# A change to a kernel

A Trainium2 kernel in raw Bass. Each change is traced through the code before it is run; then its result is given, and at the end why.

## The inputs

From the reference program:

~~~python
D_MODEL = 1024
BATCH = 1
SEQ = 256
DEPTH = 1
D_FF = 2816
PLE_DIM = 256
HG_HEADS = 4
HG_KDIM = 128
HG_VDIM = 128
HG_FDIM = HG_HEADS * HG_KDIM
HG_WIDTH = HG_HEADS * HG_VDIM
CHUNK = 64
MLA_HEADS = 4
Q_LORA = 256
KV_LORA = 128
NOPE_DIM = 128
ROPE_DIM = 64
V_DIM = 128
QK_DIM = NOPE_DIM + ROPE_DIM
MLA_WIDTH = MLA_HEADS * V_DIM
QBLOCK = 128
ROPE_THETA = 10000.0
MIX_WIDTH = HG_WIDTH + MLA_WIDTH
IN_SIZES = (HG_FDIM, HG_FDIM, HG_WIDTH, HG_WIDTH, Q_LORA, KV_LORA, ROPE_DIM)
IN_WIDTH = sum(IN_SIZES)
EPS = 1e-6
POOL_GROUPS = 4
POOL_WINDOWS = (2, 4, 8, 16)
POOL_GROUP_W = 128
POOL_W = POOL_GROUPS * POOL_GROUP_W
POOL_OUT_GROUP_W = D_MODEL // POOL_GROUPS
ATTN_HEADS = 16
HEAD_DIM = 64
ATTN_W = ATTN_HEADS * HEAD_DIM
Q_BLOCK = 128
N_BRANCH = 2
IN_W = POOL_W + 3 * ATTN_W + ATTN_HEADS + N_BRANCH * D_MODEL
PEER_HEADS = 8
N_KEYS = 128
N_EXPERTS = N_KEYS * N_KEYS
PEER_HALF = 128
PEER_KEY_DIM = 2 * PEER_HALF
PEER_TOPK = 16
TOK_CHUNK = 128
N_MOD = 6
def setup_inputs(seed=0):
    out = dict(first_inputs(seed))
    for name, value in second_inputs(seed + 1).items():
        if name != "x":
            out[name + "_2"] = value
    return out
def setup_inputs(seed=0):
    import zlib
    import numpy as np
    out = dict(_drawn_inputs(seed))
    spreads = {}
    factors = {'ln_ffn1': 4.16,
     'ln_mix': 2.889,
     'hg_out_norm': 4.942,
     'q_a_norm': 8.0,
     'kv_a_norm': 7.815,
     'ln_ffn2': 5.098,
     'ln_ple': 64.0,
     'norm1_g_2': 4.739,
     'pool_scale_2': 6.008,
     'norm2_g_2': 31.832,
     'final_g_2': 7.905}
    for name, (base, spread) in spreads.items():
        noise = np.random.default_rng([zlib.crc32(name.encode()), seed]).standard_normal(out[name].shape)
        drawn = base * np.exp(spread * noise) if base else spread * noise
        out[name] = __import__('jax').numpy.asarray(drawn.astype(out[name].dtype))
    for name, factor in factors.items():
        out[name] = (out[name] * factor).astype(out[name].dtype)
    return out
~~~

## The kernel

This version passes the check below. Parts that the changes do not touch are left out, as marked.

~~~python
from contextlib import ExitStack
import numpy as np
import concourse.bass as bass
from concourse import mybir
P = 128
T = 256
TB = T // P
D = 1024
C = D // P
FF = 2816
FC = FF // P
FB = FF // T
# ... lines 13 to 16 left out
AD = 64
PH = 8
# ... lines 19 to 25 left out
BANKS = 4
# ... lines 27 to 36 left out
ARENA = 18608
# ... lines 38 to 55 left out
S_OUT2 = S_IN2 + N_IN2
S_PQ = S_OUT2 + 4
S_END = S_PQ + PH
# ... lines 59 to 67 left out
def on_vector(tile):
    n = tile // 2
    if weight_slot(S_IN2 + 2) <= n < weight_slot(S_OUT2 + 2):
        return True
    busy = any(weight_slot(lo) <= n < weight_slot(hi) for lo, hi in ((S_IN + 2, S_OUT + 2), (S_OUT2 + 2, S_PQ)))
# ... lines 73 to 89 left out
def row_homes():
    homes = [(buffer, None) for buffer in range(PH, SLOTS)]
    for step, n in tensor_order():
        homes.append((query_home(n), ("queried", n + 2)) if step == "query" else (homes[n][0], ("weighed", n + 1)))
# ... lines 94 to 99 stand in the diff
    return f"landed_rows{buffer}", 16 * sum(b == buffer for b, _ in HOMES[:g + 1])
def columns(widths):
    at, out = 0, {}
# ... lines 103 to 106 left out
VEC, N_VEC = columns([("ffn1", C), ("mix", C), ("ffn2", C), ("ple", C), ("final1", C), ("norm1", C),
                      ("norm2", C), ("pool_scale", C), ("hg_norm", HH), ("q_a", 2), ("kv_a", 1),
                      ("lb", 2 * HH), ("c", C), ("b_mod", 6 * C), ("b_f", 1)])
CON, N_CON = columns([("ident", P), ("swap", ROPE), ("causal", 2 * P), ("iota", TK), ("inv_freq", 1),
# ... lines 111 to 113 left out
class Chain:
# ... lines 115 to 122 left out
    def apart(self):
        self.eng.sem_inc(self.waited, 1)
# ... lines 125 to 129 left out
def program(nc, a, out):
    with ExitStack() as ctx:
        sems = {}
        def S(name):
            if name not in sems:
                sems[name] = ctx.enter_context(nc.semaphore(name))
            return sems[name]
        def sb(name, shape, dt=F32):
            return ctx.enter_context(nc.sbuf_tensor(name, shape, dt))
        ps = ctx.enter_context(nc.psum_tensor("ps", [P, 8, 512], F32))
# ... lines 140 to 143 left out
        keys = sb("keys", [P, 2 * PH, P])
        with nc.sbuf_tensor("rows_l", [P, 2 * D], F32) as rows_l:
# ... lines 146 to 149 left out
        sq = sb("sq", [P, C, T])
        ones = sb("ones", [P, P])
        zeros = sb("zeros", [P, P])
        pT = sb("pT", [P, 2, T])
        eps = sb("eps", [P, 2])
        mod = sb("mod", [P, 6 * C])
        coef = sb("coef", [P, 4 * C])
# ... lines 157 to 159 left out
        with nc.sbuf_tensor("rows_s", [P, 2 * D], F32) as rows_s:
            pass
        wf = sb("wf", [P, C, 96])
        std = sb("std", [P, 2, T])
        cos = sb("cos", [ROPE, T])
        rstd = sb("rstd", [P, 2, T])
        rinv = sb("rinv", [P, 2 * TB])
        with nc.sbuf_tensor("rows_w", [P, 4, 2 * D], F32) as rows_w:
# ... lines 168 to 170 left out
        with nc.sbuf_tensor("rows_x", [P, 2, 2 * D], F32) as rows_x:
# ... lines 172 to 174 left out
        with nc.sbuf_tensor("arena", [P, ARENA], F32) as arena:
# ... lines 176 to 185 left out
        def heads(ap, n):
            return ap.rearrange("p (h t) -> p h t", h=n)
        def V(name, j=0, n=1):
            lo = VEC[name][0] + j
            return vec[:, lo:lo + n]
# ... lines 191 to 193 left out
        ident = K("ident")
        w_q_up = small[:, slice(*SMALL["w_q_up"])].rearrange("p (k n) -> p k n", k=2)
        w_kv_up = small[:, slice(*SMALL["w_kv_up"])].rearrange("p (h n) -> p h n", h=HH)
        w_ple = small[:, slice(*SMALL["w_ple"])].rearrange("p (k n) -> p k n", k=2)
        w_pool = small[:, slice(*SMALL["w_pool"])].rearrange("p (g n) -> p g n", g=4)
        ff = carve([("gu", 2 * FC * T), ("wm", MOD_RING * SLOT), ("sum", MOD_RING * T), ("ang", 4 * T), ("pos", T)])
        wm = ff["wm"].rearrange("p (r k n) -> p r k n", r=MOD_RING, k=C)
        mod_sum = heads(ff["sum"], MOD_RING)
        ang, posi = heads(ff["ang"], 4)[0:ROPE], ff["pos"][0:ROPE].bitcast(I32)
# ... lines 203 to 207 left out
        m["pr"] = arena[:, 4096:4096 + 1536]
        hq, hk, hqf = heads(m["q"], HH), heads(m["k"], HH), heads(m["qf"], HH)
        scT = m["sc"].rearrange("p (h b t) -> p h b t", h=HH, b=TB)
        sc7 = heads(m["sc7"], HH)
        hv = m["v"].rearrange("p (b n) -> p b n", b=TB)
        hg, ho = heads(m["g"], HH), heads(m["o"], HH)
        csq, osq, ostd = sq[:, 0:3, :], sq[:, 0:HH, :], sq[:, HH:C, :]
        cq, cqn = heads(m["cq"], 3), heads(m["cqn"], 3)
        xr, rot, rt = (heads(x, HH + 1) for x in (m["xr"], m["rot"], m["prT"][:, 0:(HH + 1) * T]))
        qn, kn = heads(m["qn"], HH), heads(m["kn"], HH)
        va = m["va"].rearrange("p (b n) -> p b n", b=TB)
        mixed = sq
        s = carve([("qp", AH * T), ("kp", AH * T), ("v", TB * D), ("ga", C * T), ("gb", C * T),
                   ("pr", 1536), ("prT", 1536), ("st", 64), ("dg", 1024)])
        s["f"] = s["prT"]
        qp, kp = heads(s["qp"], AH), heads(s["kp"], AH)
        v2 = s["v"].rearrange("p (b n) -> p b n", b=TB)
        ga, gb = heads(s["ga"], C), heads(s["gb"], C)
# ... lines 226 to 230 left out
        pooled = s1[:, :, 16:16 + T]
        fl = heads(s["f"], 6)
        e = carve([("qT", 4 * T), ("rows", 6 * 2 * D), ("h2", TB * D), ("junk", D), ("wk", 3 * 256), ("oh", 2 * 256),
# ... lines 234 to 239 stand in the diff
        out_rows = h[:, :, :].rearrange("p c t -> p (c t)").rearrange("p (b n) -> p b n", b=TB)
        scores = small[:, 0:PH * 512].rearrange("p (h b n) -> p h b n", h=PH, b=TB)
        squares = scores[:, 0:4, 0, :]
        def pair(r):
            return ps[:, r, :].rearrange("p (t n) -> p t n", t=2)
# ... lines 245 to 249 left out
        def buffer(s):
            if s < 6:
                return rows_a[:, s, :]
            if s < 8:
                return ring[:, (weight_slot(S_PQ) + s - 6) % RAW, :]
# ... lines 255 to 276 left out
        def _(sp):
            def row(src, at):
                return src[at, :, :] if isinstance(at, int) else src[bass.ds(at, 1), :, :].rearrange("a p n -> p (a n)")
            def load(slot, turn=0):
                r, src = slot % RAW, row(a["w"], turn + slot)
                if slot >= RAW:
                    for t in range(2):
                        name, n = low_part(2 * (slot - RAW) + t)
                        sp.wait_ge(S(name), turn + n)
                        if not isinstance(turn, int):
                            sp.sem_inc(S("sp_waited"), 1)
# ... lines 288 to 294 left out
            def load_later(i):
# ... lines 296 to 307 left out
                if i == 6:
                    sp.dma_start(keys[:, :, :], a["keys"]).then_inc(S("small_landed"), 16)
# ... lines 310 to 357 left out
        def _(pe):
            mm = nc.tensor.matmul
            def bank(n, turn=0):
                if n >= BANKS:
                    pe.wait_ge(S("banks_freed"), turn + (n - BANKS + 1))
                return n % BANKS
# ... lines 364 to 367 left out
            def features(n, turn=0, split_at=None, between=None, halves=(0, 1)):
                r = bank(n, turn)
                for t in halves:
# ... lines 371 to 373 left out
                    for k in range(C):
                        if split_at is not None and t == 0:
                            pe.wait_ge(S("high_x"), split_at * C + k + 1)
                        mm(to, hi[:, k, :], nh[:, k, :], start=(k == 0), stop=False)
                        mm(to, lo[:, k, :], nh[:, k, :], start=False, stop=False)
                    for k in range(C):
                        if split_at is not None and t == 0:
                            pe.wait_ge(S("low_x"), split_at * C + k + 1)
# ... lines 382 to 385 left out
            def tokens(n):
# ... lines 387 to 392 left out
                for b in range(TB):
                    for k in range(C):
                        cols = slice(b * P, (b + 1) * P)
# ... lines 396 to 407 left out
            def keep_busy(n, bank):
                for _ in range(n):
                    mm(ps[:, bank, 3 * P:4 * P], ones[:, :], ones[:, :], start=True, stop=True, skip_group_check=True)
# ... lines 411 to 418 left out
            def square_sum(m, c):
                pe.wait_ge(S("squared"), m * C + c + 1)
                if c == 0 and m:
                    pe.wait_ge(S("std_ready"), m)
                last = sums_of_tokens(4, sq, c)
                if c == C - 1:
                    last.then_inc(S("sum_ready"), 1)
            def spread(m):
                pe.wait_ge(S("root_inverted"), m + 1)
                for b in range(TB):
                    last = mm(ps[:, 4, T + b * P:T + (b + 1) * P], rinv[:, b:b + 1].to_broadcast([P, P]), ident,
                              start=True, stop=True, skip_group_check=True)
                last.then_inc(S("spread"), 1)
            def swiglu(n, mod, blocks_before, m, split_at):
# ... lines 433 to 436 left out
                with pe.Fori(1, turns) as i:
                    for j in range(4):
                        features(n + j, i * 4)
                        if j == 1:
                            modulation(mod - MOD_RING, i * 2)
# ... lines 442 to 444 left out
                for j in range(C):
                    r = bank(first + j)
# ... lines 447 to 460 left out
                    if j == 0:
                        modulation(mod + (turns - 1) * MOD_RING)
                    if j == 6:
                        modulation(mod + turns * MOD_RING)
                    if j >= 2:
                        square_sum(m, j - 2)
                square_sum(m, C - 2)
                square_sum(m, C - 1)
                keep_busy(3, bank=6)
                spread(m)
                keep_busy(3, bank=6)
# ... lines 472 to 476 left out
            def plain_spread():
                pe.wait_ge(S("plain_inverted"), 1)
                for b in range(TB):
# ... lines 480 to 489 stand in the diff
                        extra(j)
                    if j >= 1:
                        for c in (2 * j - 2, 2 * j - 1):
# ... lines 493 to 506 stand in the diff
                    plain_sum(C - 1)
                else:
                    keep_busy(3, bank=(slot + 2) % BANKS)
# ... lines 510 to 517 left out
            def turn_probs(n, at):
                probs, inverse = at["pr"], at["dg"]
                pe.wait_ge(S("inverses"), 2 * n + 1)
                for hd in range(4):
                    cols = slice(hd * P, (hd + 1) * P)
                    mm(ps[:, 5, cols], probs[:, cols], inverse[:, cols], start=True, stop=True)
                pe.wait_ge(S("inverses"), 2 * n + 2)
                for b in range(TB):
# ... lines 526 to 538 left out
            keep_busy(36, bank=5)
            for c in range(C):
                square_sum(0, c)
            pe.wait_ge(S("con_landed"), 16)
            keep_busy(3, bank=5)
            spread(0)
            keep_busy(3, bank=5)
# ... lines 546 to 562 left out
            def latent_sums():
# ... lines 564 to 567 left out
                mm(to[:, 1, :], ones[:, :], csq[:, 2, :], start=True, stop=True).then_inc(S("latent_ready"), 1)
# ... lines 569 to 640 left out
            for hd in range(HH):
                to = ps[:, hd // 2, (hd % 2) * T:(hd % 2 + 1) * T]
                cols = slice(hd * P, (hd + 1) * P)
# ... lines 644 to 656 left out
            def mla_value(hd):
                to = ps[:, 5 + hd // 2, (hd % 2) * T:(hd % 2 + 1) * T]
                pt = m["prT"]
                cols = slice(hd * P, (hd + 1) * P)
# ... lines 661 to 704 left out
            def fa_value(group):
                def value(hd):
# ... lines 707 to 709 left out
                    pt, cols = s["prT"], slice(head * AD, (head + 1) * AD)
# ... lines 711 to 723 left out
            def pool_product(g):
# ... lines 725 to 727 left out
                elif g == 3:
# ... lines 729 to 764 left out
            features(slot + 9, halves=(0,))
            pool_product(2)
            features(slot + 9, halves=(1,))
# ... lines 768 to 775 stand in the diff
                    pe.wait_ge(S(f"landed{slot % RAW}"), 16 * (slot // RAW + 1))
                else:
                    pe.wait_ge(S(f"query_landed{hd}"), 16)
# ... lines 779 to 802 stand in the diff
                for t in range(2):
                    for k in range(C):
                        last = mm(pair(r)[:, t, :], w[t][:, k, :], sq[:, k, :], start=(k == 0), stop=(k == C - 1))
                    if t == 0:
                        between()
                last.then_inc(S("queried"), 1)
            def key_scores(hd):
                r = (S_PQ + hd) % BANKS
                pe.wait_ge(S("queries_copied"), hd + 2)
                for b in range(TB):
                    for p in range(2):
                        last = mm(ps[:, r, (2 * b + p) * P:(2 * b + p + 1) * P], qT[:, hd % 2 * 2 + p, b * P:(b + 1) * P],
                                  keys[:, 2 * hd + p, :], start=True, stop=True)
                last.then_inc(S("key_scores"), 1)
            turned = 0
            def turn_around(src, n):
# ... lines 819 to 821 left out
                elif turned == 1:
                    pe.wait_ge(S("banks_freed"), S_PQ + 1)
# ... lines 824 to 826 left out
                for c in range(4):
                    last = nc.tensor.transpose(ps[:, 6 + turned % 2, c * P:(c + 1) * P],
                                               src[:, half * 4 + c, b * P:(b + 1) * P], ident)
                last.then_inc(S("turned"), 1)
                turned += 1
            def turn_residual():
                pe.wait_ge(S("banks_freed"), S_END)
                for b in range(TB):
                    for c in range(C):
                        last = nc.tensor.transpose(ps[:, 2 * b + c // 4, (c % 4) * P:(c % 4 + 1) * P],
                                                   h[:, c, b * P:(b + 1) * P], ident)
                last.then_inc(S("residual_turned"), 1)
            def weigh(acc, j, k, rows, first=False):
                pe.wait_ge(S("diagonals"), j * TK + (k + 1))
                half = mm(ps[:, acc, :], diagonal(k), rows[:, D:D + 512], start=first, stop=False,
                          skip_group_check=True)
                if k == TK - 1:
                    half.then_inc(S("half_weighed"), 1)
                mm(ps[:, acc + 1, :], diagonal(k), rows[:, D + 512:2 * D], start=first, stop=False,
                   skip_group_check=True).then_inc(S("weighed"), 1)
# ... lines 847 to 851 left out
            for step, n in tensor_order():
# ... lines 853 to 856 left out
                if step == "query" and n == 1:
# ... lines 858 to 860 left out
                    pe.wait_ge(S("gate_columns"), 1)
                    for part in range(2):
                        turn_around(gtb, part)
                if step == "query" and n >= 2:
                    query(n, lambda: key_scores(n - 1))
                    if n == 2:
                        for part in range(2, 4):
                            turn_around(sq, part)
# ... lines 869 to 876 left out
        def _(act):
# ... lines 878 to 883 left out
            def square(m, c):
                if m == 0:
                    act.wait_ge(S(f"x_landed{c // (C // 2)}"), 16)
                else:
                    n = {1: S_DOWN1, 2: S_OUT, 3: S_DOWN2, 4: S_PLE, 5: S_OUT2}[m] + (c if m in (1, 3) else c // 2)
# ... lines 889 to 892 left out
                scale = coef[:, 3 * C + c:3 * C + c + 1] if m == 4 else 1.0
                fn(sq[:, c, :], h[:, c, :], ACT.Square, scale=scale).then_inc(S("squared"), 1)
            def plain_square(c):
                fn(ga[:, c, :], h[:, c, :], ACT.Square).then_inc(S("plain_squared"), 1)
            def load_root():
                fn(std[:, 1, 4:5], eps[:, 0:1], ACT.Sqrt)
            def root(m):
                act.wait_ge(S("sum_ready"), m + 1)
                fn(std[:, 0, 0:TB], ps[:, 4, 0:T:P], ACT.Sqrt, bias=eps[:, 1:2] if m == 4 else eps[:, 0:1], scale=1.0 / D
                   ).then_inc(S("std_ready"), 1)
            def shift(k, first):
                for c in range(C if k == 0 else 0):
                    act.wait_ge(S("scaled"), c + 1)
                    fn(nh[:, c, :], sq[:, c, :], ACT.Identity, bias=mod[:, first + c:first + c + 1]
                       ).then_inc(S("high_x"), 1)
# ... lines 908 to 914 stand in the diff
                slot = tile // 2
                if tile % 2 == 0:
                    act.wait_ge(S(f"landed{slot % RAW}"), turn * (16 // RAW) + 16 * (slot // RAW + 1))
# ... lines 918 to 920 left out
                fn(whi[:, tile % TILES, :], ring[:, slot % RAW, at:at + TILE], ACT.Copy).then_inc(S("high_w"), 1)
            tile = 0
            def highs(n, turn=0):
                nonlocal tile
                while tile < min(n, 2 * weight_slot(S_PQ)):
# ... lines 926 to 930 left out
            def high_x(c, x=sq):
                fn(nh[:, c, :], x[:, c, :], ACT.Copy).then_inc(S("high_x"), 1)
# ... lines 933 to 937 left out
            fn(std[:, 1, 0:1], eps[:, 0:1], ACT.Sqrt)
# ... lines 939 to 948 left out
            def sines():
                act.wait_ge(S("angle"), 1)
                own(fn(sin[:, :], ang[:, 0, :], ACT.Sin))
                fn(cos[:, :], ang[:, 0, :], ACT.Sin, scale=0.5).then_inc(S("sines"), 1)
            def gate(n, b, before, turn=0):
# ... lines 954 to 956 left out
                fn(silu[:, :, :], pair(n % BANKS), ACT.Silu).then_inc(S("silu_ready"), 1)
                product(n + 1, turn)
                act.wait_ge(S("banks_freed"), turn + n + 2)
                fn(gh[:, 2 * b:2 * b + 2, :] if isinstance(b, int) else gh[:, bass.ds(b * 2, 2), :],
                   silu[:, :, :], ACT.Copy).then_inc(S("high_gu"), 1)
# ... lines 962 to 1014 left out
            fn(std[:, 1, :], ps[:, 6, T:2 * T], ACT.Sqrt, bias=eps[:, 0:1], scale=1.0 / P).then_inc(S("latent_copied"), 1)
# ... lines 1016 to 1032 left out
            fn(m["o"], ps[:, 0:2, :].rearrange("p b n -> p (b n)"), ACT.Copy).then_inc(S("hg_copied"), 1)
            act.wait_ge(S("hg_sums"), 1)
            fn(ostd[:, :, :].rearrange("p h t -> p (h t)"), ps[:, 2:4, :].rearrange("p b n -> p (b n)"), ACT.Sqrt,
               bias=eps[:, 0:1], scale=1.0 / P).then_inc(S("hg_std"), 1)
# ... lines 1037 to 1043 left out
            def turned_probs(n, prT):
# ... lines 1045 to 1047 left out
                fn(prT, ps[:, 5:8, :].rearrange("p b n -> p (b n)"), ACT.Copy).then_inc(S("probsT_copied"), 1)
# ... lines 1049 to 1068 left out
            for j in range(4):
# ... lines 1070 to 1072 left out
                fn(silu[:, :, :], pair((S_PLE + j) % BANKS), ACT.Sigmoid).then_inc(S("ple_gate"), 1)
# ... lines 1074 to 1085 left out
            fn(std[:, 1, 0:TB], ps[:, 7, 0:T:P], ACT.Sqrt, bias=eps[:, 0:1], scale=1.0 / D).then_inc(S("plain_std"), 1)
# ... lines 1087 to 1089 left out
            for dst, base in ((qp, S_IN2), (kp, S_IN2 + 4)):
                for j in range(4):
                    product(base + j)
                    src = pair((base + j) % BANKS)
                    fn(dst[0:AD, 4 * j:4 * j + 4:2, :], src[0:AD, :, :], ACT.Copy)
                    copied(base + j, fn(dst[AD:P, 4 * j + 1:4 * j + 4:2, :], src[AD:P, :, :], ACT.Copy))
# ... lines 1096 to 1099 left out
            for j in range(4):
                product(S_IN2 + 8 + j)
                copied(S_IN2 + 8 + j, fn(v2[:, :, j * T:(j + 1) * T], pair((S_IN2 + 8 + j) % BANKS), ACT.Copy))
            def in2_out(j):
                slot = S_IN2 + 12 + j
                product(slot)
                if j < 2:
                    copied(slot, fn(up[:, 2 * j:2 * j + 2, 16:16 + T], pair(slot % BANKS), ACT.Copy))
                else:
                    to = gb if j < 6 else ga
                    c = (j - 2) % 4 * 2
                    copied(slot, fn(to[:, c:c + 2, :], pair(slot % BANKS), ACT.Sigmoid))
# ... lines 1112 to 1131 left out
            in2_out(8)
            turned_probs(4, s["prT"])
            in2_out(9)
# ... lines 1135 to 1146 stand in the diff
                act.wait_ge(S("chosen"), j + 1)
                fn(u["expo"], u["vals"][:, 32:48], ACT.Exp, bias=u["less"], accum_out=u["total"]
                   ).then_inc(S("gates_exp"), 1)
            def turned_out(to):
                nonlocal turned
                act.wait_ge(S("turned"), turned + 1)
# ... lines 1153 to 1161 stand in the diff
                act.wait_ge(S("queried"), hd + 2)
                if hd >= 2:
                    act.wait_ge(S("key_scores"), hd)
                fn(qT[:, hd % 2 * 2:hd % 2 * 2 + 2, :], pair((S_PQ + hd) % BANKS), ACT.Copy
                   ).then_inc(S("queries_copied"), 1)
            def scores_out(hd):
                act.wait_ge(S("key_scores"), hd + 2)
                fn(scores[:, hd, :, :].rearrange("p b n -> p (b n)"), ps[:, (S_PQ + hd) % BANKS, :], ACT.Copy
                   ).then_inc(S("banks_freed"), 1)
            def activate(j, q, first, size):
# ... lines 1172 to 1176 left out
                for k in range(first, first + size):
# ... lines 1178 to 1180 left out
                    fn(diagonal(g), ident, ACT.Copy, scale=u["w"][:, k:k + 1]).then_inc(S("diagonals"), 1)
            def finish(b):
                if b == 1:
                    fn(lb[:, 7, 3:4], eps[:, 0:1], ACT.Sqrt)
                for x in range(2):
                    at = slice(x * 512, (x + 1) * 512)
# ... lines 1187 to 1190 left out
                act.wait_ge(S("squares_summed"), 2 * b + 2)
                act.wait_ge(S("first_half"), b + 1)
                fn(lb[:, 6 + b, 0:1], lb[:, 4 + b, 1:2], ACT.Sqrt, bias=lb[:, 6 + b, 2:3], scale=1.0 / D
# ... lines 1194 to 1199 stand in the diff
                turned_out(h2[:, 0, n * 512:(n + 1) * 512])
            for n in range(2):
                turned_out(gtrow[:, n * 512:(n + 1) * 512])
# ... lines 1203 to 1242 left out
            fn(out_rows[:, 1, 0:512], e["junk"][:, 0:512], ACT.Copy, scale=lb[:, 7, 1:2]).then_inc(S("second_ready"), 1)
# ... lines 1244 to 1246 left out
        def _(dve):
            v = nc.vector
            own = Chain(dve, S("dve_own"), S("dve_waited"))
            def cols(ap, n):
                return ap.unsqueeze(2).to_broadcast([ap.shape[0], ap.shape[1], n])
            def over(ap, n):
                return ap.unsqueeze(1).to_broadcast([ap.shape[0], n, ap.shape[1]])
            def inverse_std(m):
                dve.wait_ge(S("std_ready"), m + 1)
                v.reciprocal(rinv[:, 0:TB], std[:, 0, 0:TB]).then_inc(S("root_inverted"), 1)
            def scaled(m, gain, to, sem):
                dve.wait_ge(S("spread"), m + 1)
# ... lines 1259 to 1261 left out
            def norm(m, gain, to, sem):
                inverse_std(m)
                scaled(m, gain, to, sem)
# ... lines 1265 to 1279 left out
            def low_shifted(at, first):
                for c in range(C):
                    dve.wait_ge(S("high_x"), at * C + c + 1)
                    v.scalar_tensor_tensor(nl[:, c, :], sq[:, c, :], mod[:, first + c:first + c + 1],
                                           nh[:, c, :].bitcast(F32), ALU.add, ALU.subtract).then_inc(S("low_x"), 1)
# ... lines 1285 to 1290 left out
            def angles(part):
                if part == 0:
                    rows = V("lb", 0, 2 * HH).rearrange("p (r h) -> p r h", r=2)
                    own(v.tensor_tensor(lb[:, 4, :], rows[:, 0, :], rows[:, 1, :], ALU.max))
                    v.tensor_tensor(lb[:, 0:2, :], rows, over(lb[:, 4, :], 2), ALU.subtract).then_inc(S("lb_shifted"), 1)
# ... lines 1296 to 1325 left out
            def weighted(j, pairs, turn=0, part=None):
# ... lines 1327 to 1335 left out
                if part in (None, 1):
                    dve.sem_inc(S("mod_summed"), 1)
# ... lines 1338 to 1357 left out
            def half_residual(slot, mod):
                turns = FB // 2
                for j in range(C):
                    product(slot + j)
                    v.scalar_tensor_tensor(h[:, j, :], ps[:, (slot + j) % BANKS, 0:T], 0.5, h[:, j, :], ALU.mult,
                                           ALU.add).then_inc(S("banks_freed"), 1)
# ... lines 1364 to 1371 left out
            dve.sem_inc(S("gain_squared"), 1)
# ... lines 1373 to 1393 left out
            def widen(n):
# ... lines 1395 to 1403 left out
                dve.sem_inc(S("level_operands"), 1)
# ... lines 1405 to 1416 left out
            for n in range(2, LEVELS + 1):
# ... lines 1418 to 1422 left out
                if n >= 5:
# ... lines 1424 to 1429 left out
                    dve.sem_inc(S("rotated"), 1)
            dve.wait_ge(S("level_ready"), LEVELS + 2)
            v.tensor_copy(m["sc7"], ps[:, 4, :]).then_inc(S("scores_built"), 1)
            v.tensor_tensor(rot[0:ROPE, :, :], rot[0:ROPE, :, :], rt[0:ROPE, :, :], ALU.add).then_inc(S("rope_done"), 1)
# ... lines 1434 to 1445 left out
            def inverses(n, at):
                st = at["st"]
                for b in range(TB):
                    dve.wait_ge(S("probs_exp"), TB * n + b + 1)
                    own(v.reciprocal(st[:, 16 + 4 * b:20 + 4 * b], st[:, 8 + 4 * b:12 + 4 * b]))
                    v.tensor_tensor(heads(at["dg"][:, b * 512:(b + 1) * 512], 4), over(ident, 4),
                                    cols(st[:, 16 + 4 * b:20 + 4 * b], P), ALU.mult).then_inc(S("inverses"), 1)
# ... lines 1453 to 1478 left out
            for j in range(4):
# ... lines 1480 to 1486 left out
                dve.sem_inc(S("ple_added"), 1)
            def modulated_norm(m, gain, scale_at, also=None):
                co = coef[:, 0:C]
                own(v.tensor_scalar(coef[:, C:2 * C], mod[:, scale_at:scale_at + C], 1.0, None, ALU.add))
                own(v.tensor_tensor(co, coef[:, C:2 * C], gain, ALU.mult))
                if also is not None:
                    own(v.tensor_tensor(co, co, also, ALU.mult))
                norm(m, co, sq, "scaled")
# ... lines 1495 to 1497 left out
            v.reciprocal(rinv[:, TB:2 * TB], std[:, 1, 0:TB]).then_inc(S("plain_inverted"), 1)
# ... lines 1499 to 1528 left out
            def attended(group):
# ... lines 1530 to 1532 left out
                v.tensor_tensor(gb[:, two, :], gb[:, two, :], pair(4), ALU.mult).then_inc(S("attended_read"), 1)
            def pool_gated(g):
                dve.wait_ge(S("pool_ready"), g + 1)
                dve.wait_ge(S("banks_freed"), S_IN2 + 19 + g)
                for t in range(2):
                    c = 2 * g + t
                    last = v.scalar_tensor_tensor(ga[:, c, :], ps[:, 5 if g == 3 else 4, t * T:(t + 1) * T],
                                                  V("pool_scale", c), ga[:, c, :], ALU.mult, ALU.mult)
                last.then_inc(S("pool_read"), 1)
            def branch(g):
                dve.wait_ge(S("pool_read"), g + 1)
                dve.wait_ge(S("attended_read"), g + 2)
                two = slice(2 * g, 2 * g + 2)
                v.tensor_tensor(gb[:, two, :], gb[:, two, :], ga[:, two, :], ALU.add).then_inc(S("branches"), 1)
            scale = float(AD) ** -0.5
            lows(first + 26)
            logits(1, s, scale)
# ... lines 1550 to 1552 left out
            logits(2, s, scale)
# ... lines 1554 to 1557 left out
            logits(3, s, scale)
# ... lines 1559 to 1561 left out
            logits(4, s, scale)
# ... lines 1563 to 1572 left out
            lows(first + 47)
            branch(2)
            pool_gated(3)
# ... lines 1576 to 1581 stand in the diff
                    c = 2 * j + t
# ... lines 1583 to 1591 stand in the diff
            def top16(values, to_values, to_index, spare):
                own(v.max(to_values[:, 0:8], values))
                v.max_index(to_index[:, 0:8], to_values[:, 0:8], values)
# ... lines 1595 to 1597 left out
            def choose_keys(j, p):
# ... lines 1599 to 1601 left out
                else:
                    dve.wait_ge(S("banks_freed"), S_PQ + head + 1)
                top16(scores[:, head, b, p * NK:(p + 1) * NK], unit(j)["vals"][:, p * 16:(p + 1) * 16],
                      index[:, p * 16:(p + 1) * 16], work[:, 256:256 + NK])
            def pair_sums(j):
                u = unit(j)
                own(v.tensor_copy(work[:, 512:544], index))
                own(v.tensor_tensor(cand.rearrange("p (i j) -> p i j", i=TK), cols(u["vals"][:, 0:TK], TK),
                                    over(u["vals"][:, TK:2 * TK], TK), ALU.add))
# ... lines 1611 to 1615 left out
            def half_experts(lo):
                at = slice(lo, lo + TK // 2)
# ... lines 1618 to 1625 left out
                own(v.tensor_tensor(hot, at_list.unsqueeze(3).to_broadcast(shape),
                                    iota.unsqueeze(1).unsqueeze(1).to_broadcast(shape), ALU.is_equal))
                lists = work[:, 512:544].rearrange("p (s j) -> p s j", s=2).unsqueeze(2).to_broadcast(shape)
                own(v.tensor_tensor(hot, hot, lists, ALU.mult))
                own(v.tensor_reduce(value, hot, AX, ALU.add))
                v.scalar_tensor_tensor(unit(0)["index"][:, at], value[:, 0, :], float(NK), value[:, 1, :],
                                       ALU.mult, ALU.add).then_inc(S("first_indices"), 1)
            def choose_first():
# ... lines 1634 to 1644 left out
                dve.sem_inc(S("indices"), 1)
            def choose_experts(j):
# ... lines 1647 to 1657 left out
                v.scalar_tensor_tensor(unit(j)["index"], work[:, 576:592], float(NK), work[:, 592:608],
                                       ALU.mult, ALU.add).then_inc(S("indices"), 1)
# ... lines 1660 to 1668 left out
            def dots(j, first, size):
                u = unit(j)
                for k in range(first, first + size):
# ... lines 1672 to 1675 left out
                    v.tensor_tensor_reduce(out=row, in0=row, in1=h2[:, j // PH, :], scale=1.0,
                                           scalar=0.0, op0=ALU.mult, op1=ALU.add, accum_out=u["dots"][:, k:k + 1]
                                           ).then_inc(S("dotted"), 1)
            def weigh(j, q, first, size):
                u, at = unit(j), slice(first, first + size)
# ... lines 1681 to 1686 left out
            def total(b):
                for x in range(2):
                    at = slice(x * 512, (x + 1) * 512)
# ... lines 1690 to 1694 left out
                    own(v.tensor_tensor(out_rows[:, b, at], e["junk"][:, at], ps[:, 2 * b + x, :], ALU.add))
                    dve.sem_inc(S("summed"), 1)
                dve.wait_ge(S("squares_summed"), 2 * b + 1)
                v.tensor_scalar(lb[:, 6 + b, 2:3], lb[:, 4 + b, 0:1], 1.0 / D, EPS, ALU.mult, ALU.add
# ... lines 1699 to 1706 left out
            def scaled_last():
                own(v.tensor_tensor(e["junk"][:, 0:512], out_rows[:, 1, 0:512], fgrow[:, 0:512], ALU.mult))
                dve.sem_inc(S("gained"), 1)
                inverse(1)
                dve.sem_inc(S("inverted"), 1)
                v.scalar_tensor_tensor(out_rows[:, 1, 512:D], out_rows[:, 1, 512:D], lb[:, 7, 1:2], fgrow[:, 512:D],
                                       ALU.mult, ALU.mult).then_inc(S("out_ready"), 1)
# ... lines 1714 to 1719 stand in the diff
            dve.wait_ge(S("turned_copied"), 2)
            dots(0, 0, GROUP)
            weigh(0, 0, 0, GROUP)
# ... lines 1723 to 1746 left out
        def _(pool):
# ... lines 1748 to 1751 left out
            g.memset(zeros[:, :], 0.0)
            g.memset(ones[:, :], 1.0).then_inc(S("constants"), 2)
# ... lines 1754 to 1779 left out
            pool.sem_inc(S("padded"), 1)
# ... lines 1781 to 1785 left out
            for dst, src, first, lag in ((s1, up, 0, 1), (s2, s1, 1, 2), (s4, s2, 1, 4), (s8, s4, 1, 8)):
                groups = dst.shape[1]
                own(g.tensor_tensor(dst[:, :, t0:t0 + T], src[:, first:first + groups, t0:t0 + T],
                                    src[:, first:first + groups, t0 - lag:t0 - lag + T], ALU.add))
                if lag in (2, 8):
                    split(n, n + 1)
                    n += 1
            for k, src in enumerate((s1, s2, s4, s8)):
                own(g.tensor_tensor(pooled[:, k, :], src[:, 0, t0:t0 + T], inv_count[:, k, :], ALU.mult))
# ... lines 1795 to 1800 stand in the diff
                    pool.wait_ge(S("first_indices"), 1 + (k > 0))
                elif k == 0:
                    pool.wait_ge(S("indices"), j + 1)
# ... lines 1804 to 1818 left out
def constants():
    con = np.zeros((P, N_CON), np.float32)
    def put(name, value, rows=P):
        con[:rows, CON[name][0]:CON[name][1]] = value
    put("ident", np.eye(P))
    swap = np.zeros((ROPE, ROPE))
# ... lines 1825 to 1830 left out
    put("causal", np.concatenate([np.zeros((P, P)), tri], 1))
# ... lines 1832 to 1909 left out
~~~

## The check

Each version is built for the chip and then run in the instruction-level simulator with its race detector on. The run must end, and the outputs must be finite and agree with the reference within bounds. A version can fail by a data race, a semaphore race, a deadlock, NaN or inf, wrong values, a read of memory that it has not written, or a refusal by the build. The simulator fills memory that was never written with NaN and refuses most reads of bytes that still belong to an earlier tile. The race detector takes semaphore waits and drains, with what follows from them, as order. Queue order serves between TensorE's matmuls and transposes, except in the row-tile case below; on another engine it does not order a compute instruction's write after an earlier compute instruction's read, whatever the distance. It also counts as data races, when nothing orders them, two engines on one PSUM bank and 32-partition quadrant, reads included; two matmuls from different row tiles of one tiling mode into one bank and quadrant; and two Pool instructions in which different Q7 cores both read or both write the same 16 partitions, the cores being counted from each operand's start partition. A wait on an engine's compute instruction covers its earlier compute instructions. Most reads of SBUF or PSUM bytes last written under another tensor's name are refused, padding included.

## Change 1, to the kernel above

~~~diff
--- before.py
+++ after.py
@@ -94,6 +94,7 @@
     return homes[:UNITS * TK]
 HOMES = row_homes()
 LOOPED = 2
+BY_VECTOR = 3
 assert all(HOMES[g][0] == HOMES[g - TK][0] for g in range((LOOPED + 1) * TK, UNITS * TK))
 def rows_landed(g):
     buffer = HOMES[g][0]
@@ -234,6 +235,9 @@
                    ("vals", FEW * 64), ("sel", 32), ("few", FEW * 96)])
         qT = heads(e["qT"], 4)
         h2 = e["h2"].rearrange("p (b n) -> p b n", b=TB)
+        raised = arena[:, 13312:13312 + 2 * C * (P + 1)].rearrange("p (c b n) -> p c b n", c=C, b=TB)
+        shift_query = std[:, 0, 8:10]
+        first_raw = ps[:, S_PQ % BANKS, 0:2 * (P + 1)].rearrange("p (t n) -> p t n", t=2)
         gtrow, fgrow = small[:, PH * 512:PH * 512 + D], e["qT"]
         gtb = inv_count[:, :, :].rearrange("p g t -> p (g t)").rearrange("p (c t) -> p c t", c=C)
         rows_a = heads(e["rows"], 6)
@@ -480,10 +484,7 @@
                     last = mm(ps[:, 7, T + b * P:T + (b + 1) * P], rinv[:, TB + b:TB + b + 1].to_broadcast([P, P]), ident,
                               start=True, stop=True, skip_group_check=True)
                 last.then_inc(S("plain_spread"), 1)
-            def open_sums(bank):
-                mm(ps[:, bank, 0:T], zeros[:, :], ones[:, :].unsqueeze(1).to_broadcast([P, TB, P]), start=True,
-                   stop=False, skip_group_check=True)
-            def residual(slot, split_at, m, extra=None, plain=False, opened=()):
+            def residual(slot, split_at, m, extra=None, plain=False):
                 for j in range(4):
                     features(slot + j, split_at=None if j else split_at)
                     if extra:
@@ -493,14 +494,11 @@
                             square_sum(m, c)
                             if plain:
                                 plain_sum(c)
+                if m == 5:
+                    return
                 square_sum(m, C - 2)
                 square_sum(m, C - 1)
-                if opened:
-                    bank(slot + 4)
-                    for r in opened:
-                        open_sums(r)
-                else:
-                    keep_busy(3, bank=(slot + 2) % BANKS)
+                keep_busy(3, bank=(slot + 2) % BANKS)
                 spread(m)
                 if plain:
                     plain_sum(C - 2)
@@ -768,8 +766,7 @@
             pool_product(3)
             pe.wait_ge(S("pool_read"), 3)
             fa_values(3)
-            first_banks = (S_PQ % BANKS, 5)
-            residual(S_OUT2, 6, 5, opened=first_banks)
+            residual(S_OUT2, 6, 5)
             def query_weights(hd):
                 if hd < RAW:
                     slot = weight_slot(S_PQ + hd)
@@ -779,24 +776,48 @@
                 raw = buffer(query_home(hd))
                 return [blocks(raw[:, t * TILE:(t + 1) * TILE]) for t in range(2)]
             def first_scores(b):
-                pe.wait_ge(S("queries_copied"), b + 1)
+                if b == 1:
+                    pe.wait_ge(S("queries_copied"), 2)
                 for p in range(2):
-                    last = mm(ps[:, 6 + b, p * P:(p + 1) * P], qT[:, p, b * P:(b + 1) * P], keys[:, p, :],
-                              start=True, stop=True)
+                    to = ps[:, 6 + b, p * P:(p + 1) * P]
+                    if b == 0:
+                        pe.wait_ge(S("shift_copied"), 1)
+                        mm(to, shift_query[:, p:p + 1].to_broadcast([P, P]), keys[:, p, :], start=True, stop=False)
+                        pe.wait_ge(S("queries_copied"), 1)
+                    last = mm(to, qT[:, p, b * P:(b + 1) * P], keys[:, p, :], start=(b == 1), stop=True)
                 last.then_inc(S("key_scores"), 1)
+            def first_product(w, k):
+                pe.wait_ge(S("raised"), k + 2)
+                for t in range(2):
+                    last = mm(first_raw[:, t, :], w[t][:, k, :], raised[:, k, 0, :], start=False, stop=(k == C - 1),
+                              skip_group_check=True)
+                if k == C - 1:
+                    last.then_inc(S("queried"), 1)
             def first_query():
                 w = query_weights(0)
+                bank(S_PQ)
+                mm(ps[:, S_PQ % BANKS, 0:2 * (P + 1)], zeros[:, :], ones[:, 0:1].to_broadcast([P, 2 * (P + 1)]), start=True,
+                   stop=False, skip_group_check=True)
+                for k in range(C // 2):
+                    first_product(w, k)
+                square_sum(5, C - 2)
+                square_sum(5, C - 1)
+                for k in range(C // 2, C):
+                    first_product(w, k)
+                spread(5)
                 for b in range(TB):
-                    cols = slice(b * P, (b + 1) * P)
+                    last = mm(ps[:, 7, b * P:(b + 1) * P], rinv[:, b:b + 1].to_broadcast([P, P]), ident,
+                              start=True, stop=True)
+                last.then_inc(S("spread_again"), 1)
+                first_scores(0)
+                r = (S_PQ + 3) % BANKS
+                bank(S_PQ + 3 - BANKS + 1)
+                for t in range(2):
                     for k in range(C):
-                        if b == 0:
+                        if t == 0:
                             pe.wait_ge(S("shifted"), C + k + 1)
-                        for t in range(2):
-                            last = mm(ps[:, first_banks[b], t * P:(t + 1) * P], w[t][:, k, :], sq[:, k, cols],
-                                      start=False, stop=(k == C - 1), skip_group_check=True)
-                        if b == 1 and k == 1:
-                            first_scores(0)
-                    last.then_inc(S("queried"), 1)
+                        last = mm(pair(r)[:, t, 0:P], w[t][:, k, :], sq[:, k, P:T], start=(k == 0), stop=(k == C - 1))
+                last.then_inc(S("queried"), 1)
             def query(hd, between):
                 w = query_weights(hd)
                 r = bank(S_PQ + hd)
@@ -908,7 +929,12 @@
                 if k == 0:
                     act.wait_ge(S("low_x"), 6 * C)
                 for c in range(C):
-                    act.wait_ge(S("scaled"), k * C + c + 1)
+                    if k == 0:
+                        act.wait_ge(S("scaled"), c + 1)
+                    elif c < BY_VECTOR:
+                        act.wait_ge(S("query_scaled"), c + 1)
+                    else:
+                        act.wait_ge(S("rest_scaled"), c - BY_VECTOR + 1)
                     fn(sq[:, c, :], sq[:, c, :], ACT.Identity, bias=mod[:, first + c:first + c + 1]
                        ).then_inc(S("shifted"), 1)
             def high(tile, turn=0):
@@ -1135,12 +1161,25 @@
             for c in range(C):
                 act.wait_ge(S("branches"), c // 2 + 1)
                 high_x(c, gb)
+            def raise_query(c):
+                fn(raised[:, c, :, 0:P], heads(h[:, c, :], TB), ACT.Copy, scale=coef[:, c:c + 1]).then_inc(S("raised"), 1)
             for c in range(C):
                 square(5, c)
+                if c == 0:
+                    act.wait_ge(S("query_scale"), 1)
+                    fn(raised[:, :, 0, P], mod[:, 3 * C:4 * C], ACT.Copy).then_inc(S("raised"), 1)
+                if c < C - 2:
+                    raise_query(c)
                 if c == C - 3:
                     load_root()
+            raise_query(C - 2)
+            raise_query(C - 1)
             root(5)
-            shift(1, 3 * C)
+            act.wait_ge(S("queried"), 1)
+            fn(qT[:, 0:2, 0:P], first_raw[:, :, 0:P], ACT.Copy).then_inc(S("raw_copied"), 1)
+            fn(shift_query, first_raw[:, :, P], ACT.Copy).then_inc(S("shift_copied"), 1)
+            act.wait_ge(S("spread_again"), 1)
+            fn(rstd[:, 0, :], ps[:, 7, 0:T], ACT.Copy).then_inc(S("spread_copied"), 1)
             turned = 0
             def gate_exp(j):
                 u = unit(j)
@@ -1153,9 +1192,9 @@
                 fn(to, ps[:, 6 + turned % 2, :], ACT.Copy).then_inc(S("turned_copied"), 1)
                 turned += 1
             def first_out(b):
-                act.wait_ge(S("queried"), b + 1)
-                fn(qT[:, 0:2, b * P:(b + 1) * P], heads(ps[:, (S_PQ % BANKS, 5)[b], 0:T], 2), ACT.Copy
-                   ).then_inc(S("queries_copied"), 1)
+                if b == 1:
+                    act.wait_ge(S("queried"), 2)
+                    fn(qT[:, 0:2, P:T], pair((S_PQ + 3) % BANKS)[:, :, 0:P], ACT.Copy).then_inc(S("queries_copied"), 1)
                 act.wait_ge(S("key_scores"), b + 1)
                 fn(scores[:, 0, b, :], ps[:, 6 + b, 0:T], ACT.Copy).then_inc(S(("first_copied", "banks_freed")[b]), 1)
             def query_out(hd):
@@ -1194,6 +1233,7 @@
                    ).then_inc(S("last_std"), 1)
             act.wait_ge(S("banks_freed"), S_PQ)
             first_out(0)
+            shift(1, 3 * C)
             first_out(1)
             query_out(1)
             for n in range(2):
@@ -1576,6 +1616,9 @@
             attended(3)
             branch(3)
             low_x(6, gb)
+            own(v.tensor_scalar(coef[:, C:2 * C], mod[:, 4 * C:5 * C], 1.0, None, ALU.add))
+            own(v.tensor_tensor(coef[:, 0:C], coef[:, C:2 * C], V("norm2", 0, C), ALU.mult))
+            dve.sem_inc(S("query_scale"), 1)
             for j in range(4):
                 product(S_OUT2 + j)
                 for t in range(2):
@@ -1583,9 +1626,14 @@
                     ins = v.scalar_tensor_tensor(h[:, c, :], pair((S_OUT2 + j) % BANKS)[:, t, :],
                                                  mod[:, 2 * C + c:2 * C + c + 1], h[:, c, :], ALU.mult, ALU.add)
                 ins.then_inc(S("banks_freed"), 1)
-            modulated_norm(5, V("norm2", 0, C), 4 * C)
-            v.tensor_tensor(gtb, cols(mod[:, 5 * C:6 * C], P),
-                            ones[:, :].unsqueeze(1).to_broadcast([P, C, P]), ALU.mult).then_inc(S("gate_columns"), 1)
+            inverse_std(5)
+            dve.wait_ge(S("raw_copied"), 1)
+            dve.wait_ge(S("spread"), 6)
+            v.tensor_tensor(qT[:, 0:2, 0:P], qT[:, 0:2, 0:P], over(ps[:, 4, T:T + P], 2), ALU.mult
+                            ).then_inc(S("queries_copied"), 1)
+            for c in range(BY_VECTOR):
+                v.scalar_tensor_tensor(sq[:, c, :], h[:, c, :], coef[:, c:c + 1], ps[:, 4, T:2 * T], ALU.mult,
+                                       ALU.mult).then_inc(S("query_scaled"), 1)
             iota = K("iota")
             work, index = e["wk"], e["sel"].bitcast(U32)
             cand = work[:, 0:256]
@@ -1714,6 +1762,8 @@
             choose(0, 0)
             choose(0, 1)
             choose_first()
+            v.tensor_tensor(gtb, cols(mod[:, 5 * C:6 * C], P),
+                            ones[:, :].unsqueeze(1).to_broadcast([P, C, P]), ALU.mult).then_inc(S("gate_columns"), 1)
             choose(1, 0)
             choose(1, 1)
             choose(1, 2)
@@ -1795,6 +1845,11 @@
             split(n, n + 1)
             g.tensor_tensor(pooled[:, :, :], pooled[:, :, :], up[:, :, t0:t0 + T], ALU.subtract).then_inc(S("pooled"), 1)
             split(n + 1, S_PQ)
+            pool.wait_ge(S("spread_copied"), 1)
+            for c in range(BY_VECTOR, C):
+                g.tensor_tensor(heads(sq[:, c, :], TB), raised[:, c, :, 0:P], heads(rstd[:, 0, :], TB), ALU.mult
+                                ).then_inc(S("rest_scaled"), 1)
+            pool.wait_ge(S("rest_scaled"), C - BY_VECTOR)
             def fetch(j, k):
                 g = j * TK + k
                 if j == 0 and k in (0, TK // 2):
~~~

### Trace

1. Hunks in order.
- BY_VECTOR = 3.
- Views: `raised` (arena 13312, 8·2·129 floats), `shift_query` (std[:,0,8:10]), `first_raw` (258 columns of bank S_PQ%4).
- PE: `open_sums` removed; `residual` returns early for m == 5.
- PE: `first_scores`, `first_product`, `first_query` rewritten on banks S_PQ%4, 4, 7, 6 and (S_PQ+3)%4.
- ACT `shift(1)`: waits on `query_scaled` and `rest_scaled`.
- ACT among and after the squares: writes `raised`; after them it copies raw queries, shift and rstd.
- ACT `first_out`: block 0 copy gone, block 1 bank changed, `shift(1)` moved between the two calls.
- DVE: coefficients earlier, block 0 multiply, three sq chunks, gtb moved.
- Pool: five sq chunks, then a wait.

2. Bytes of `raised`. It covers floats 13312 to 15376. In the s carve qp ends at 4096, kp 8192, v 10240, ga 12288, gb 14336, pr 15872. So it lies on gb chunks 4..7 and on pr. Does a write meet a reader of gb? ACT `high_x(c, gb)` and DVE `low_x(6, gb)` feed the S_OUT2 products. `act.wait_ge(S("query_scale"), 1)` comes after low_x on DVE, and square(5,0) waits for a bank freed from a product that consumed the high parts. pr was last used by attention, which those products depend on. Closed.

3. In the e carve qT is 0..1024, rows 1024..13312, h2 13312..15360, junk starts at 15360. Rows do not touch `raised`. h2 is written by `turned_out`, which ACT issues after `shift(1)`. That call waits for rest_scaled 5, so Pool's reads are finished, and ACT waited for `queried` 1, so PE's reads are too. The 16 floats in junk are used far later. Closed.

4. `raised` counts. The column copy gives 1, raise_query(0) gives 2, chunk 5 gives 7, chunks 6 and 7 give 8 and 9. PE waits k+2: k=0 wants 2, k=3 wants 5, k=7 wants 9. The column raised[:,:,0,P] is complete at 1, so each 129-wide moving operand is written. h[6] and h[7] are read after square(5,6) and square(5,7), which wait for their residual adds.

5. Could PE and ACT block each other? PE does k=0..3, then sums of chunks 6 and 7 (residual did 0..5: j=1,2,3). ACT produces squares and raises in order without needing PE beyond slot S_OUT2+3. sum_ready 6 lets root(5) give std_ready 6, DVE gives root_inverted 6, and PE spread(5) runs after the products. Before root(5) ACT needs nothing later from PE. No cycle.

6. PSUM. `bank(S_PQ)` waits banks_freed ≥ S_PQ-3, which is slot S_OUT2's release. The zero matmul opens all 258 columns with start=True; the 16 products use start=False, and nothing else starts in that bank, so both 129-column halves keep their bits, as the Trainium skill's "PSUM — Partial Sum Buffer" page says of groups in one bank. 258 fp32 fit 512.

7. `bank(S_PQ + 3 - BANKS + 1)` is also bank(S_PQ), a wait for only S_PQ-3, while bank (S_PQ+3)%4 held slot S_PQ-1. Is the DVE read of that slot ordered? PE passed square_sum(5,7), which waits for ACT square(5,7); that reads h[7] after the release of slot S_OUT2+3, banks_freed S_PQ. Moreover `shifted` follows. The short wait is covered transitively.

8. Bank 7: spread_again writes it and ACT copies it to rstd. first_scores(1) waits queries_copied 2, an ACT increment after that copy. Bank 6: the p=0 group is shift (start) plus qT (stop) before p=1 starts, so clearing the bits loses nothing. Bank 4: DVE reads the spread half while PE works on 7, 6 and r; ACT reads S_PQ%4 and 7. Bank 4 is not shared meanwhile.

9. queries_copied mixes engines: DVE gives 1, ACT first_out(1) gives 2, query_out(1) gives 3. Can ACT's increment satisfy the wait for 1? ACT waits `queried` 2, which PE issues after first_scores(0), itself past the wait for 1. Ordered. key_scores(1) waits 3, consistent.

10. query(3) reuses bank r with a wait for S_PQ. ACT's read of r signals queries_copied 2, on which PE has already waited. query(4) reuses S_PQ%4 with S_PQ+1, later than the raw copies.

11. Arithmetic: the query is w·(coef·h)·rstd + w·shift. DVE multiplies the token columns by rstd[token]; the scores add the broadcast shift query times keys. mod 3C is the shift and 4C the scale, as before. The sq chunks get h·coef·rstd from DVE (0..2) and raised·rstd from Pool (3..7), then the bias. Each chunk is written once.

12. sq writers: DVE after spread 6, Pool after spread_copied; both follow PE's square reads and ACT's square writes. `shift(1)` waits c+1 for 0..2 and 1..5 for 3..7. PE waits C+k+1 on `shifted`. ACT reaches it after key_scores 1, which needs no shift. No cycle. Pool operands are all SBUF; DVE's multiply has one PSUM input.

13. Aliasing of rows_s: wf 768, std 512, cos 256, rstd 512 sum to 2048 floats, the size of rows_s. Can a gather overwrite shift_query or rstd? Fetches need first_indices, which need first_scores(0), so shift_query has been read. Pool waits `rest_scaled` 5 before fetching, so rstd has been read. ACT's writes precede both. Closed.

14. coef rewrite: the first own() targets C:2C, and its completion precedes the write to 0:C; older DVE readers are covered. gtb: PE waits gate_columns before transposing; DVE reaches it after choose_first, whose printed inputs are the block 0 scores. Its middle lines are left out. Any late `scaled` wait in left-out lines cannot be tested.

15. Forecast: no fault follows from the printed lines. The riskiest access is Pool and ACT sharing rstd and `raised` under rows_s and h2; `pool.wait_ge(S("rest_scaled"), C - BY_VECTOR)` and shift's waits close it. The short bank wait closes through `squared`. A pass is expected.

Verdict before the run: it passes the check (chance of passing: 80 in 100).

### Result

The version passed the check. It also gave the right result on a Trainium2 chip.

## Why change 1 passed

A near version failed with a data race:

~~~text
RaceCondition: Single-core race (core 0)
WRITE(rows_s) without proper synchronization with prior op READ(rstd) which is Pool instruction #137, but this WRITE is only synchronized with Pool instructions through #132. The current op is SDMA packets on SWDGE queue 0 (qPoolDynamic) engines 0,1,2,3,4,5,6,7,8,9,10,11,12,13,14,15 (#6 on engine 0).
Prior Instruction I-11411 :  PL TensorTensor out=[dt.float32@sq_set+1792:[[2048, 128], [1, 256]]] in=[dt.float32@arena_set+15118:[[18608, 128], [129, 2], [1, 128]], dt.float32@rstd_set:[[512, 128], [1, 256]]] op=AluOpType.mult  update:S[rest_scaled]++1
[cut]
~~~

From that version to this one:

~~~diff
--- before.py
+++ after.py
@@ -238,6 +238,5 @@
         raised = arena[:, 13312:13312 + 2 * C * (P + 1)].rearrange("p (c b n) -> p c b n", c=C, b=TB)
         shift_query = std[:, 0, 8:10]
-        first_banks = (S_PQ % BANKS, 5)
-        first_raw = ps[:, first_banks[0]:6:5 - first_banks[0], 0:P + 1]
+        first_raw = ps[:, S_PQ % BANKS, 0:2 * (P + 1)].rearrange("p (t n) -> p t n", t=2)
         gtrow, fgrow = small[:, PH * 512:PH * 512 + D], e["qT"]
         gtb = inv_count[:, :, :].rearrange("p g t -> p (g t)").rearrange("p (c t) -> p c t", c=C)
@@ -791,5 +790,6 @@
                 pe.wait_ge(S("raised"), k + 2)
                 for t in range(2):
-                    last = mm(first_raw[:, t, :], w[t][:, k, :], raised[:, k, 0, :], start=(k == 0), stop=(k == C - 1))
+                    last = mm(first_raw[:, t, :], w[t][:, k, :], raised[:, k, 0, :], start=False, stop=(k == C - 1),
+                              skip_group_check=True)
                 if k == C - 1:
                     last.then_inc(S("queried"), 1)
@@ -797,4 +797,6 @@
                 w = query_weights(0)
                 bank(S_PQ)
+                mm(ps[:, S_PQ % BANKS, 0:2 * (P + 1)], zeros[:, :], ones[:, 0:1].to_broadcast([P, 2 * (P + 1)]), start=True,
+                   stop=False, skip_group_check=True)
                 for k in range(C // 2):
                     first_product(w, k)
@@ -1848,4 +1850,5 @@
                 g.tensor_tensor(heads(sq[:, c, :], TB), raised[:, c, :, 0:P], heads(rstd[:, 0, :], TB), ALU.mult
                                 ).then_inc(S("rest_scaled"), 1)
+            pool.wait_ge(S("rest_scaled"), C - BY_VECTOR)
             def fetch(j, k):
                 g = j * TK + k
~~~

The easiest place to break was the hand-over of `rstd` to the gathers. Pool reads `rstd[:, 0, :]` in its five multiplies, and `rows_s` is allocated over `wf`, `std`, `cos` and `rstd`: 768 + 512 + 256 + 512 = 2048 floats. The first fetches wait on `first_indices`. DVE raises it from block 0 scores, which need no Pool multiply, so that wait orders nothing about Pool's reads.

`pool.wait_ge(S("rest_scaled"), C - BY_VECTOR)` orders them: 8 - 3 = 5, one increment per multiply, waited for before any fetch is issued.

The near version lacked this line. Its message names a write of `rows_s` by SWDGE against a read of `rstd` by Pool #137, with synchronization only through #132, so five instructions were uncovered. The named input at arena 15118 is 13312 + 7·258, and the output at 1792 is 7·256: chunk 7, the last multiply.

The rule comes from the message: issue order on Pool does not order a DMA's write after an earlier Pool compute read. The GPSIMD page agrees in kind, since completion holds back only what waits on the semaphore. The other hunks shown alter the PSUM layout of `first_raw` and do not touch this pair. The near version on a chip: not run.

The trace in hindsight. The forecast was right. Step 13 decided it: it added `rows_s` to 2048 floats and found the `rest_scaled` wait of 5 ahead of the fetches, the very pair in the near version's message.

One step has false words. Step 11: "Each chunk is written once." Each `sq` chunk is scaled once by DVE or Pool and then written again in place by `shift(1)`; the value formula stands.

The pass settles, for this run, the short `bank(S_PQ + 3 - BANKS + 1)` wait of step 7 and the reuse of `gb` in step 2; both leaned on the left-out wait in `square`. It also settles the left-out choice and `scaled` lines of step 14. Step 10 relied on the left-out place where `first_scores(1)` is called.

To carry over. When a change gives Pool compute reads of a buffer that later gathers overwrite under another name, check that semaphore waits or drains, with what follows from them, order the gathers after the last such read, because a wait on the gather's indices need not cover it.
